# A change to a kernel

A Trainium2 kernel in Tile for eight cores. Each change is traced through the code before it is run; then its result is given, and at the end why.

## The inputs

From the reference program:

~~~python
D_MODEL = 1024
BATCH = 1
SEQ = 512
DEPTH = 2
N_MIXERS = 2
HEAD_DIM = 128
N_MAIN_HEADS = 12
N_MEM_HEADS = 4
N_MEM = 256
INNER = (N_MAIN_HEADS + N_MEM_HEADS) * HEAD_DIM
MAIN_W = N_MAIN_HEADS * HEAD_DIM
MEM_W = N_MEM_HEADS * HEAD_DIM
RET_KEY_DIM = HEAD_DIM // 2
BLOCK_Q = 128
RET_CHUNK = 128
ROPE_BASE = 10000.0
EPS = 1e-6
NEG = -1e30
FOX_IN = 3 * MAIN_W + N_MAIN_HEADS + MEM_W + INNER
RET_IN = 2 * N_MAIN_HEADS * RET_KEY_DIM + MAIN_W + MEM_W + INNER
N_FOX = len(range(0, DEPTH, N_MIXERS))
N_RET = len(range(1, DEPTH, N_MIXERS))
kernel_name = "fox_retention_interleaved_hybrid"
_drawn_inputs = setup_float32
def setup_float32(seed: int = 0) -> dict:
    key = jax.random.key(0)
    ks = jax.random.split(key, 10)
    f32 = jnp.float32
    x = jax.random.normal(ks[0], (BATCH, SEQ, D_MODEL), f32)
    mem = jax.random.normal(ks[1], (BATCH, N_MEM, D_MODEL), f32)
    norm_g = 1.0 + 0.02 * jax.random.normal(ks[2], (DEPTH, D_MODEL), f32)
    fox_w_in = jax.random.normal(ks[3], (N_FOX, D_MODEL, FOX_IN), f32) * D_MODEL ** -0.5
    fox_b_f = 3.0 + 0.5 * jax.random.normal(ks[4], (N_FOX, N_MAIN_HEADS), f32)
    ret_w_in = jax.random.normal(ks[5], (N_RET, D_MODEL, RET_IN), f32) * D_MODEL ** -0.5
    mem_norm_g = 1.0 + 0.02 * jax.random.normal(ks[6], (D_MODEL,), f32)
    w_mem_kv = jax.random.normal(ks[7], (DEPTH, D_MODEL, 2 * MEM_W), f32) * D_MODEL ** -0.5
    w_out = jax.random.normal(ks[8], (DEPTH, INNER, D_MODEL), f32) * INNER ** -0.5
    final_norm_g = 1.0 + 0.02 * jax.random.normal(ks[9], (D_MODEL,), f32)
    return {"x": x, "mem": mem, "norm_g": norm_g, "fox_w_in": fox_w_in, "fox_b_f": fox_b_f,
            "ret_w_in": ret_w_in, "mem_norm_g": mem_norm_g, "w_mem_kv": w_mem_kv,
            "w_out": w_out, "final_norm_g": final_norm_g}
def setup_float32(seed=0):
    import zlib
    import numpy as np
    out = dict(_drawn_inputs(seed))
    spreads = {}
    factors = {'norm_g': 2.703, 'mem_norm_g': 8.0, 'final_norm_g': 2.846}
    for name, (base, spread) in spreads.items():
        noise = np.random.default_rng([zlib.crc32(name.encode()), seed]).standard_normal(out[name].shape)
        drawn = base * np.exp(spread * noise) if base else spread * noise
        out[name] = __import__('jax').numpy.asarray(drawn.astype(out[name].dtype))
    for name, factor in factors.items():
        out[name] = (out[name] * factor).astype(out[name].dtype)
    return out
def setup_inputs():
    return {k: jnp.asarray(v).astype(jnp.bfloat16) for k, v in setup_float32(0).items()}
~~~

## The kernel

This version passes the check below. Parts that the changes do not touch are left out, as marked.

~~~python
import numpy as np
import concourse.bass as bass
from concourse import mybir
F = mybir.ActivationFunctionType
A = mybir.AluOpType
X = mybir.AxisListType.X
BF = mybir.dt.bfloat16
HF = mybir.dt.float16
F32 = mybir.dt.float32
ALL = [list(range(8))]
NH = 12
EPS = 1e-6
NEG = -1e30
CS = 64.0
def input_shard_spec():
    return {}
def _ret_tables():
    half = 32
    pos = np.arange(512, dtype=np.float64)
    inv = 1.0 / (10000.0 ** (np.arange(half) / half))
    ang = inv[:, None] * pos[None, :]
    cos = np.concatenate([np.cos(ang), np.cos(ang)], 0)
# ... lines 23 to 33 left out
def _sel_tables():
    sel = np.zeros((8, NH, 2, 128), np.float32)
    for pid in range(8):
        g, par = pid // 2, pid % 2
        sel[pid, 3 * g + 2 * par, 0] = CS
        sel[pid, 3 * g + 1, 1] = CS
    return sel
def _mask_tables():
    tab = np.zeros((2, 128, 1280), np.float32)
    r = np.arange(128)
    for p in range(2):
        rows = (p * 128 + r, (3 - p) * 128 + r)
        tab[p, :, 0:256] = np.where(np.arange(256)[None, :] <= rows[0][:, None], 0.0, NEG)
        tab[p, :, 256:512] = np.where(np.arange(256, 512)[None, :] <= rows[1][:, None], 0.0, NEG)
        for i, (jb, j) in enumerate(((0, 0), (0, 1), (1, 0), (1, 1), (2, 1), (3, 1))):
            tab[p, :, 512 + i * 128 : 640 + i * 128] = (jb * 128 + r)[:, None] <= rows[j][None, :]
    return tab
def kernel(tc, ins, outs):
# ... lines 52 to 60 left out
    perm_d = nc.inline_tensor(perm_np.astype(ml_dtypes.bfloat16), name="perm_tab")
    W1, W2, WKV, WO = ins["fox_w_in"], ins["ret_w_in"], ins["w_mem_kv"], ins["w_out"]
    with (
        tc.sbuf_pool(name="const", bufs=1) as cst,
        tc.sbuf_pool(name="work", bufs=1) as wk,
        tc.sbuf_pool(name="rot", bufs=3) as rot,
        tc.psum_pool(name="ps", bufs=2) as ps,
        tc.manual_schedule(engines={mybir.EngineType.PE, mybir.EngineType.Activation, mybir.EngineType.DVE}),
    ):
        LNEXP, SILU = "natural_log_exp_and_others", "silu_and_others"
        nc.scalar.preload_act_table_set(LNEXP)
        xT = wk.tile([128, 8, 512], BF, name="xT", tag="bigF")
        for a, b in ((0, 4), (4, 6), (6, 8)):
            nc.scalar.dma_start_transpose(out=xT[:, a:b, :], in_=ins["x"][0, :, 128 * a : 128 * b])
        wf = wk.tile([128, 8, NH], BF, name="wf")
        gst1 = cst.tile([16, 128], BF, name="gst1")
        gst2 = cst.tile([16, 128], BF, name="gst2")
        nc.sync.dma_start(out=gst1[:], in_=ins["norm_g"].rearrange("l (a p) -> (l a) p", p=128))
        nc.sync.dma_start(out=wf[:], in_=ins["fox_w_in"][0, :, 4608:4620].rearrange("(a p) c -> p a c", p=128))
        pid = nc.sync.partition_id()
        grp, par = pid // 2, pid % 2
        hm = grp * 3 + par * 2
        hs = grp * 3 + 1
        ppid = nc.tensor.partition_id()
        ppar = ppid % 2
        psel = (ppid // 2 + 1) // 2 % 2
        slot = (ppar * 128, 128 - ppar * 128)
        qrow = (ppar * 128, 384 - ppar * 128)
        def wtile(name, cols, tag=None):
            return wk.tile([128, 8, cols], BF, name=name, tag=tag or name)
        def wload(dst, src, off, n):
            nc.sync.dma_start(out=dst, in_=src[:, bass.ds(off, n)].rearrange("(a p) c -> p a c", p=128))
        bfc = cst.tile([NH, 1], BF, name="bfc")
# ... lines 94 to 104 left out
        mt = cst.tile([128, 1280], BF, name="mt")
        nc.sync.dma_start(out=mt[:], in_=mask_d[bass.ds(par, 1), :, :].rearrange("o p c -> (o p) c"))
        sel = cst.tile([NH, 2, 128], HF, name="sel")
        nc.sync.dma_start(out=sel[:], in_=sel_d[bass.ds(pid, 1), :, :, :].rearrange("o h a b -> (o h) a b"))
        mT = wk.tile([128, 8, 256], BF, name="mT")
# ... lines 110 to 112 left out
        wkm = [wtile(f"wkm{l}", 128) for l in range(2)]
        wvm = [wtile(f"wvm{l}", 128) for l in range(2)]
        wz1 = wtile("wz1", 256)
# ... lines 116 to 118 left out
        wz1c = wtile("wz1c", 128)
        wload(wz1c[:], W1[0], grp * 128 + Z1 + 1536, 128)
        xres = wk.tile([64, 1024], BF, name="xres")
        nc.sync.dma_start(out=xres[:], in_=ins["x"][0, bass.ds(pid * 64, 64), :])
        wo = [wk.tile([128, 2, 8, 1024], BF, name="wo0", tag="wo"), None]
        def woload(l):
            mainv = WO[l, 0:1536, :].rearrange("(g h p) c -> p g h c", p=128, h=3)
            wv = wo[l][:, 0, :, :].rearrange("p (g q) c -> p g q c", q=2)
            for q in range(2):
                nc.sync.dma_start(out=wv[:, :, q, :], in_=mainv[:, :, 2 * q, :])
            nc.sync.dma_start(out=wo[l][:, 1, 0:4, :], in_=mainv[:, :, 1, :])
            nc.sync.dma_start(out=wo[l][:, 1, 4:8, :], in_=WO[l, 1536:2048, :].rearrange("(r p) c -> p r c", p=128))
        woload(0)
        perm = cst.tile([128, 128], BF, name="perm")
        nc.sync.dma_start(out=perm[:], in_=perm_d[:, :])
        V2, K2, Q2, QM2, Z2 = 1536, 768, 0, 3072, 3584
        wq2 = wtile("wq2", 128)
        wk2 = wtile("wk2", 128)
        wload(wk2[:, :, 0:64], W2[0], hs * 64 + K2, 64)
        wload(wk2[:, :, 64:128], W2[0], hm * 64 + K2, 64)
        wload(wq2[:, :, 0:64], W2[0], hs * 64 + Q2, 64)
        wload(wq2[:, :, 64:128], W2[0], hm * 64 + Q2, 64)
        tabs = wk.tile([128, 4, 512], BF, name="tabs", tag="w4b")
        nc.sync.dma_start(out=tabs[0:64, :, :], in_=ret_d[bass.ds(hs, 1), :, :, :].rearrange("o p a b -> (o p) a b"))
        nc.sync.dma_start(out=tabs[64:128, :, :], in_=ret_d[bass.ds(hm, 1), :, :, :].rearrange("o p a b -> (o p) a b"))
        wload(wkm[1][:], WKV[1], grp * 128, 128)
        wload(wvm[1][:], WKV[1], grp * 128 + 512, 128)
        wz2 = wtile("wz2", 256)
        wz2c = wtile("wz2c", 128)
        wqm2 = wtile("wqm2", 128)
        wv2 = wtile("wv2", 256, "w4a")
        identf = cst.tile([128, 128], F32, name="identf")
        ident = cst.tile([128, 128], BF, name="ident")
        identh = cst.tile([128, 128], HF, name="identh")
        nmask = cst.tile([128, 128], BF, name="nmask")
        tri1 = cst.tile([128, 128], BF, name="tri1")
        ones_f = cst.tile([128, 128], F32, name="ones_f")
        ones_b = cst.tile([128, 512], BF, name="ones_b")
        epsc = cst.tile([128, 1], F32, name="epsc")
        nc.vector.memset(ones_b[:], 1.0)
        nc.vector.memset(epsc[:], EPS)
        onr = cst.tile([NH, 512], F32, name="onr")
        nc.gpsimd.memset(ones_f[:], 1.0)
        nc.gpsimd.affine_select(out=ident[:], in_=ones_f[:], pattern=[[-1, 128]], compare_op=A.is_equal, fill=0.0, base=0, channel_multiplier=1)
        nc.gpsimd.memset(nmask[:], 0.0)
        nc.gpsimd.affine_select(out=nmask[:], in_=nmask[:], pattern=[[-1, 128]], compare_op=A.is_ge, fill=NEG, base=0, channel_multiplier=1)
# ... lines 165 to 168 left out
        def warm(n, tag="s"):
            wm = ps.tile([128, 512], F32, name="warm", tag=tag)
            for i in range(n):
                nc.tensor.matmul(wm[:], ones_b[:, 0:128], ones_b[:], start=(i == 0), stop=(i == n - 1))
        warm(4)
        gcol = cst.tile([128, 32], F32, name="gcol")
        def gtrans(i, g):
            gps = ps.tile([128, 16], BF, name="gps", tag="proj")
            nc.tensor.transpose(gps[:], g[:], ident[0:16, 0:16])
            nc.vector.tensor_copy(out=gcol[:, 16 * i : 16 * i + 16], in_=gps[:])
        gtrans(0, gst1)
        warm(2)
        bfu = cst.tile([NH, 1], F32, name="bfu")
        def inv_rms(dst, ssq, n):
            p0 = ssq.shape[0]
            tmp = rot.tile([128, 512], F32, name="lnt", tag="t")
            w = ssq.shape[-1]
            nc.scalar.activation(out=tmp[0:p0, 0:w], in_=ssq, func=F.Ln, scale=1.0 / n, bias=epsc[0:p0, :])
            nc.scalar.activation(out=dst, in_=tmp[0:p0, 0:w], func=F.Exp, scale=-0.5)
        def bcast_mm(hl, cols, name):
            dst = ps.tile([128, 512], F32, name=name, tag="s")
            for b, c in enumerate(cols):
                for i, t in enumerate(hl):
                    nc.tensor.matmul(dst[:, b * 128 : (b + 1) * 128], t[:, bass.ds(c, 1)].to_broadcast([128, 128]), identh[:], start=(b == 0 and i == 0), stop=(b == len(cols) - 1 and i == 1))
            return dst
        def hilo_cols(col, nb, name):
            hi = cst.tile([128, 4], HF, name=name + "h")
            lo = cst.tile([128, 4], HF, name=name + "l")
            nc.vector.tensor_copy(out=hi[:, 0:nb], in_=col)
            nc.vector.tensor_tensor(out=lo[:, 0:nb], in0=col, in1=hi[:, 0:nb], op=A.subtract)
            return hi, lo
        xg = wk.tile([128, 8, 512], HF, name="xg")
        xsq = wk.tile([128, 8, 512], BF, name="xsq", tag="bigA")
        ssx = ps.tile([128, 4], F32, name="ssx", tag="s")
        for k0, k1 in ((0, 4), (4, 6), (6, 8)):
            for k in range(k0, k1):
                nc.vector.tensor_scalar(out=xg[:, k, :], in0=xT[:, k, :], scalar1=gcol[:, k : k + 1], scalar2=None, op0=A.mult)
            for k in range(k0, k1):
                if k % 2 == 0:
                    nc.scalar.square(out=xsq[:, k, :], in_=xT[:, k, :])
                else:
                    nc.vector.tensor_tensor(out=xsq[:, k, :], in0=xT[:, k, :], in1=xT[:, k, :], op=A.mult)
            for k in range(k0, k1):
                for b in range(4):
                    nc.tensor.matmul(ssx[:, b : b + 1], xsq[:, k, b * 128 : (b + 1) * 128], ones_b[:, 0:1], start=(k == 0 and b == 0), stop=(k == 7 and b == 3))
            if k1 < 8:
                warm(3 if k0 == 0 else 2, "proj")
        rstd1 = cst.tile([128, 4], F32, name="rstd1")
        inv_rms(rstd1[:], ssx[:], 1024.0)
        SC = 128.0 ** -0.5
        def proj_mm(wsl, rhs, n=512):
            p = ps.tile([128, 512], F32, name="pj", tag="proj")
            for k in range(8):
                nc.tensor.matmul(p[:, 0:n], wsl(k), rhs[:, k, 0:n], start=(k == 0), stop=(k == 7))
            return p
        rb1 = cst.tile([128, 512], F32, name="rb1")
        def evac_scaled(dst, p, sc):
            nc.vector.scalar_tensor_tensor(out=dst, in0=p[:], scalar=sc, in1=rb1[:], op0=A.mult, op1=A.mult)
        v1 = wk.tile([128, 4, 256], HF, name="v1")
        fsb = wk.tile([128, 4, NH], F32, name="fsb")
        fp = ps.tile([128, 4, NH], F32, name="fp", tag="o")
        for b in range(4):
            for k in range(8):
                nc.tensor.matmul(fp[:, b, :], xg[:, k, b * 128 : (b + 1) * 128], wf[:, k, :], start=(b == 0 and k == 0), stop=(b == 3 and k == 7))
        nc.vector.tensor_tensor(out=fsb[:], in0=fp[:], in1=rstd1[:].unsqueeze(2).to_broadcast([128, 4, NH]), op=A.mult)
        gtrans(1, gst2)
        nc.vector.tensor_copy(out=bfu[:], in_=bfc[:])
        fT = ps.tile([NH, 512], F32, name="fT", tag="o")
        for c in range(4):
            nc.tensor.matmul(fT[:, c * 128 : (c + 1) * 128], fsb[:, c, :], identf[:], is_transpose=True, start=(c == 0), stop=(c == 3))
        fab = wk.tile([NH, 512], F32, name="fab")
        fmn = wk.tile([NH, 512], F32, name="fmn")
        cneg = wk.tile([NH, 512], F32, name="cneg")
        for b in range(4):
            p = ps.tile([128, 512], F32, name="pv", tag=("proj", "pt")[b % 2])
            for k in range(8):
                nc.tensor.matmul(p[:, 0:256], xg[:, k, b * 128 : (b + 1) * 128], wv1[:, k, :], start=(k == 0), stop=(k == 7))
            if b == 0:
                hl = hilo_cols(rstd1[:], 4, "rb")
                rbp = bcast_mm(hl, range(4), "rbp")
                nc.scalar.activation(out=fab[:], in_=fT[:], func=F.Abs, bias=bfu[:])
                nc.scalar.activation(out=fab[:], in_=fab[:], func=F.Exp, scale=-1.0)
                nc.scalar.activation(out=fab[:], in_=fab[:], func=F.Ln, bias=1.0)
                nc.vector.tensor_scalar(out=fmn[:], in0=fT[:], scalar1=bfu[:], scalar2=0.0, op0=A.add, op1=A.min)
            nc.scalar.activation(out=v1[:, b, :], in_=p[:, 0:256], func=F.Copy, scale=rstd1[:, b : b + 1])
            if b == 1:
                nc.scalar.copy(out=rb1[:], in_=rbp[:])
        kT1 = wk.tile([128, 2, 512], HF, name="kT1")
        qT1 = wk.tile([128, 512], HF, name="qT1")
        qs1 = wk.tile([128, 256], HF, name="qs1")
        rb1s = cst.tile([128, 256], F32, name="rb1s")
        rsp = bcast_mm(hl, (ppar, 3 - ppar), "rsp")
        nc.scalar.copy(out=rb1s[:], in_=rsp[:, 0:256])
        nc.vector.tensor_tensor(out=fab[:], in0=fab[:], in1=fmn[:], op=A.subtract)
        nc.vector.tensor_tensor_scan(out=cneg[:], data0=onr[:], data1=fab[:], initial=0.0, op0=A.mult, op1=A.add)
        chi = wk.tile([NH, 512], HF, name="chi")
        clo = wk.tile([NH, 512], HF, name="clo")
        nc.vector.tensor_scalar(out=chi[:], in0=cneg[:], scalar1=1.0 / CS, scalar2=None, op0=A.mult)
        nc.vector.scalar_tensor_tensor(out=clo[:], in0=cneg[:], scalar=1.0 / CS, in1=chi[:], op0=A.mult, op1=A.subtract)
        pk = proj_mm(lambda k: wk1[:, k, bass.ds(slot[0], 128)], xg)
        evac_scaled(kT1[:, 0, :], pk, 1.0)
        pq = proj_mm(lambda k: wq1[:, k, bass.ds(slot[0], 128)], xg)
        evac_scaled(qT1[:], pq, SC)
        cb = wk.tile([128, 2, 512], F32, name="cb")
        for h in range(2):
            cp = ps.tile([128, 512], F32, name="cp", tag="pt")
            nc.tensor.matmul(cp[:], sel[:, h, :], chi[:], start=True, stop=False)
            nc.tensor.matmul(cp[:], sel[:, h, :], clo[:], start=False, stop=True)
            nc.scalar.copy(out=cb[:, h, :], in_=cp[:])
        class Fox:
            ps = 0.5
            def __init__(self, h, ib, vget, o, first, last):
                self.h, self.ib, self.nkb, self.vget, self.o, self.first, self.last = h, ib, ib + 1, vget, o, first, last
            def score(self):
                h, ib = self.h, self.ib
                n = self.nkb * 128
                s = ps.tile([128, 512], F32, name="s", tag="s")
# ... lines 286 to 292 left out
                t = rot.tile([128, 512], F32, name="t", tag="t")
                self.negm = rot.tile([128, 1], F32, name="negm", tag="negm")
                nc.vector.tensor_tensor_reduce(out=t[:, 0:n], in0=s[:, 0:n], in1=cb[:, h, 0:n], scale=-1.0, scalar=3e38, op0=A.add, op1=A.min, accum_out=self.negm[:])
                self.t, self.sgn = t, -1.0
            def exp(self):
                n = self.nkb * 128
                self.p = rot.tile([128, 512], HF, name="p", tag="p")
                self.rs = rot.tile([128, 1], F32, name="rs", tag="rs")
                nc.scalar.activation(out=self.p[:, 0:n], in_=self.t[:, 0:n], func=F.Exp, bias=self.negm[:], scale=self.sgn, accum_out=self.rs[:])
            def norm(self):
                n = self.nkb * 128
                ri = rot.tile([128, 1], F32, name="ri", tag="ri")
                nc.vector.reciprocal(out=ri[:], in_=self.rs[:])
                nc.vector.tensor_scalar(out=self.p[:, 0:n], in0=self.p[:, 0:n], scalar1=ri[:], scalar2=self.ps, op0=A.mult, op1=A.mult)
            def trans(self):
                pt = ps.tile([128, 4, 128], HF, name="pt", tag="pt")
                for kb in range(self.nkb):
                    nc.tensor.transpose(pt[:, kb, :], self.p[:, kb * 128 : (kb + 1) * 128], identh[:])
                self.pts = rot.tile([128, 4, 128], HF, name="pts", tag="pts")
                nc.scalar.copy(out=self.pts[:, 0 : self.nkb, :], in_=pt[:, 0 : self.nkb, :])
            def pv(self):
                for kb in range(self.nkb):
                    nc.tensor.matmul(self.o, self.vget(kb), self.pts[:, kb, :], start=(self.first and kb == 0), stop=(self.last and kb == self.nkb - 1))
        class Mem(Fox):
            def __init__(self, qmT, l, ib, o, first, last):
                self.qmT, self.l, self.ib, self.nkb, self.o, self.first, self.last = qmT, l, ib, 2, o, first, last
                self.vget = lambda kb: vm[l][:, kb, :]
                self.ps = 0.5 if l == 0 else 1.0
            def score(self):
                s = ps.tile([128, 512], F32, name="sm", tag="s")
                nc.tensor.matmul(s[:, 0:256], self.qmT[:, self.ib * 128 : (self.ib + 1) * 128], km[self.l][:], start=True, stop=True)
                self.negm = rot.tile([128, 1], F32, name="negmm", tag="negm")
                nc.vector.tensor_reduce(out=self.negm[:], in_=s[:, 0:256], axis=X, op=A.max, negate=True)
                self.t, self.sgn = s, 1.0
        def exchange(dst, src, inv, pat, stream):
            with tc.collective(replica_groups=ALL, shared_outs=[dst], sems=1, stream=stream) as cc:
                inc = cc.remote_dma_broadcast_einops(dst, src, remote_sem=cc.sems[0], **{inv: pat})
                cc.wait_inc(cc.sems[0], inc, acquire=[dst])
        def a2a(l, t, src):
            r = wk.tile([128, 8, 64], HF, name=f"orcv{l}{t}")
            exchange(r[:], src[:], "rearrange", "R p (S r) -> S p R r", f"a{t}")
            return r
        msq = wk.tile([128, 8, 256], BF, name="msq", tag="bigB")
        rbm = cst.tile([128, 256], F32, name="rbm")
        rstdm = cst.tile([128, 2], F32, name="rstdm")
        km = [wk.tile([128, 256], HF, name=f"km{l}") for l in range(2)]
        vm = [wk.tile([128, 2, 128], HF, name=f"vm{l}") for l in range(2)]
        mg = wk.tile([128, 8, 256], HF, name="mg")
        for i in range(2):
            nc.gpsimd.tensor_tensor(out=msq[:, 4 * i : 4 * i + 4, :], in0=mT[:, 4 * i : 4 * i + 4, :], in1=mT[:, 4 * i : 4 * i + 4, :], op=A.mult)
        for k in range(8):
            nc.gpsimd.tensor_scalar(out=mg[:, k, :], in0=mT[:, k, :], scalar1=gcol[:, 16 + k : 17 + k], scalar2=None, op0=A.mult)
        def mem_norm():
            ssm = ps.tile([128, 2], F32, name="ssm", tag="proj")
            for k in range(8):
                for b in range(2):
                    nc.tensor.matmul(ssm[:, b : b + 1], msq[:, k, b * 128 : (b + 1) * 128], ones_b[:, 0:1], start=(k == 0 and b == 0), stop=(k == 7 and b == 1))
            inv_rms(rstdm[:], ssm[:], 1024.0)
            nc.scalar.preload_act_table_set("exp_and_others")
        hlm = []
        def mem_col_a():
            hlm.extend(hilo_cols(rstdm[:], 2, "rbm"))
        def mem_col():
            rbmp = bcast_mm(hlm, range(2), "rbmp")
            nc.scalar.copy(out=rbm[:], in_=rbmp[:, 0:256])
        def mem_k(l):
            p = proj_mm(lambda k: wkm[l][:, k, :], mg, 256)
            nc.vector.tensor_tensor(out=km[l][:], in0=p[:, 0:256], in1=rbm[:], op=A.mult)
        def mem_v(l):
            p = ps.tile([128, 2, 128], F32, name="pvm", tag="proj")
            for b in range(2):
                for k in range(8):
                    nc.tensor.matmul(p[:, b, :], mg[:, k, b * 128 : (b + 1) * 128], wvm[l][:, k, :], start=(b == 0 and k == 0), stop=(b == 1 and k == 7))
            nc.vector.tensor_tensor(out=vm[l][:], in0=p[:], in1=rstdm[:].unsqueeze(2).to_broadcast([128, 2, 128]), op=A.mult)
        def halves(w, rhs):
            st = {}
            def lo():
                st["p"] = ps.tile([128, 512], F32, name="pj", tag="proj")
                for k in range(4):
                    nc.tensor.matmul(st["p"][:], w(k), rhs[:, k, :], start=(k == 0), stop=False)
            def hi():
                for k in range(4, 8):
                    nc.tensor.matmul(st["p"][:], w(k), rhs[:, k, :], start=False, stop=(k == 7))
            return lo, hi, st
        def sel_mm(p, c0, w, rhs, first, last):
            for k in range(8):
                for j in range(2):
                    nc.tensor.matmul(p[:, c0 + j * 128 : c0 + (j + 1) * 128], w(k), rhs(k, qrow[j]), start=(first and k == 0 and j == 0), stop=(last and k == 7 and j == 1))
        def xsel(k, r):
            return xg[:, k, bass.ds(r, 128)]
        qm1 = wk.tile([128, 256], HF, name="qm1")
        gt1 = wk.tile([128, 2, 512], HF, name="gt1")
        def gate_act(i, p, rb, n):
            z = rot.tile([128, 512], HF, name="z", tag="z")
            for c in range(0, 512, n):
                nc.vector.tensor_tensor(out=z[:, c : c + n], in0=p[:, c : c + n], in1=rb[:], op=A.mult)
            t = rot.tile([128, 512], HF, name="zt", tag="zt")
            nc.scalar.activation(out=t[:], in_=z[:], func=F.Tanh, scale=0.5)
            nc.vector.scalar_tensor_tensor(out=gt1[:, i, :], in0=t[:], scalar=1.0, in1=z[:], op0=A.add, op1=A.mult)
        om = ps.tile([128, 512], F32, name="om", tag="o")
        ox = ps.tile([128, 512], F32, name="ox", tag="o")
        osnd = [wk.tile([128, 512], HF, name=f"osnd{t}", tag=f"osnd{t}") for t in range(3)]
        rcv0 = [None, None, None]
        def send0(t):
            if t == 0:
                nc.vector.tensor_tensor(out=osnd[0][:], in0=om[:], in1=gt1[:, 0, :], op=A.mult)
            else:
                c = (t - 1) * 256
                for x in range(2):
                    nc.vector.tensor_tensor(
                        out=osnd[t][:].rearrange("p (j x r) -> p j x r", j=2, x=2)[:, :, x, :],
                        in0=ox[:, c : c + 256].rearrange("p (j r) -> p j r", j=2),
                        in1=gt1[:, 1, c : c + 256].rearrange("p (j r) -> p j r", j=2),
                        op=A.mult,
                    )
            rcv0[t] = a2a(0, t, osnd[t])
        blocks = [Fox(0, ib, lambda kb: v1[:, kb, bass.ds(slot[0], 128)], om[:, ib * 128 : (ib + 1) * 128], ib == 0, ib == 3) for ib in range(4)]
        blocks += [Fox(1, 2 * j + 1, lambda kb: v1[:, kb, bass.ds(slot[1], 128)], ox[:, j * 128 : (j + 1) * 128], j == 0, False) for j in range(2)]
        blocks += [Mem(qm1, 0, j, ox[:, 256 + j * 128 : 384 + j * 128], False, j == 1) for j in range(2)]
        class out_proj:
            def __init__(self, l, rcv, residual, half_done):
                self.l, self.rcv, self.residual, self.half_done, self.px = l, rcv, residual, half_done, [None, None]
            def begin(self, i):
                p = self.px[i] = ps.tile([128, 4, 64], F32, name=f"px{self.l}{i}", tag="proj")
                self.residual(i, p)
            def main(self, i):
                p = self.px[i]
                for c in range(4):
                    for R in range(8):
                        nc.tensor.matmul(p[:, c, :], wo[self.l][:, 0, R, (4 * i + c) * 128 : (4 * i + c + 1) * 128], self.rcv[0][:, R, :], start=False, stop=False)
            def part(self, i, t, last):
                p = self.px[i]
                for c in range(4):
                    for g in range(4):
                        nc.tensor.matmul(p[:, c, :], wo[self.l][:, 1, 4 * t + g, (4 * i + c) * 128 : (4 * i + c + 1) * 128], self.rcv[1 + t][:, bass.ds(psel + 2 * g, 1), :].rearrange("p a r -> p (a r)"), start=False, stop=(last and c == 3 and g == 3))
            def rest(self, t0):
                for i in range(2):
                    self.part(i, t0, False)
                for i in range(2):
                    self.part(i, 1 - t0, True)
                    self.half_done(i, self.px[i])
        x1 = wk.tile([128, 8, 64], F32, name="x1")
        x1g = wk.tile([128, 8, 64], HF, name="x1g")
        sq1 = wk.tile([128, 8, 64], BF, name="sq1")
        ss1c = []
        def res0(i, p):
            for c in range(4):
                nc.tensor.matmul(p[:, c, :], xres[:, (4 * i + c) * 128 : (4 * i + c + 1) * 128], ident[0:64, 0:64], start=(c == 0), stop=False)
        def done0(i, p):
            cs = slice(4 * i, 4 * i + 4)
            nc.scalar.square(out=sq1[:, cs, :], in_=p[:])
            if i == 1:
                ss1 = ps.tile([128, 64], F32, name="ss1", tag="s")
                ss1c.append(ss1)
                for c in range(8):
                    nc.tensor.matmul(ss1[:], ones_b[:, 0:128], sq1[:, c, :], start=(c == 0), stop=(c == 7))
            nc.vector.tensor_tensor(out=x1g[:, cs, :], in0=p[:], in1=gcol[:, 8 + 4 * i : 12 + 4 * i].unsqueeze(2).to_broadcast([128, 4, 64]), op=A.mult)
        px0 = out_proj(0, rcv0, res0, done0)
        ks_lo, ks_hi, ks = halves(lambda k: wk1[:, k, bass.ds(slot[1], 128)], xg)
        zm_lo, zm_hi, zm = halves(lambda k: wz1[:, k, bass.ds(slot[0], 128)], xg)
        sp_ = {}
        def sel_proj(key, w, c0=0, first=True, last=True):
            def f():
                if first:
                    sp_[key] = ps.tile([128, 512], F32, name="psel", tag="proj")
                sel_mm(sp_[key], c0, w, xsel, first, last)
            return f
        def evac_sel(key, dst):
            return lambda: nc.vector.scalar_tensor_tensor(out=dst[:], in0=sp_[key][:, 0:256], scalar=SC, in1=rb1s[:], op0=A.mult, op1=A.mult)
        pre = {
            0: [mem_col_a],
            1: [evac_sel("q", qs1)],
            2: [evac_sel("m", qm1)],
            6: [lambda: gate_act(1, sp_["z"], rb1s, 256)],
            8: [lambda: gate_act(0, zm["p"], rb1, 512), lambda: send0(0)],
        }
        fill = {
            -2: [mem_norm, ks_lo],
            -1: [ks_hi, lambda: evac_scaled(kT1[:, 1, :], ks["p"], 1.0)],
            0: [sel_proj("q", lambda k: wq1[:, k, bass.ds(slot[1], 128)])],
            1: [sel_proj("m", lambda k: wqm1[:, k, :]), mem_col],
            2: [lambda: mem_k(0)],
            3: [lambda: mem_v(0)],
            4: [sel_proj("z", lambda k: wz1[:, k, bass.ds(slot[1], 128)], 0, True, False)],
            5: [sel_proj("z", lambda k: wz1c[:, k, :], 256, False, True)],
            6: [zm_lo],
            7: [zm_hi],
            8: [lambda: mem_k(1)],
        }
        nb = len(blocks)
        for i in range(-2, nb + 1):
# ... lines 484 to 494 left out
                blocks[i - 1].pv()
            for f in fill.get(i, ()):
                f()
        nc.gpsimd.tensor_copy(out=wz2[0:1, 0, 0:1], in_=gt1[0:1, 0, 0:1])
        wload(wz2[:], W2[0], (grp * 3 + par) * 128 + Z2, 256)
        nc.scalar.preload_act_table_set(LNEXP)
        send0(1)
        send0(2)
        nc.gpsimd.tensor_copy(out=wz2c[0:1, 0, 0:1], in_=osnd[2][0:1, 0:1])
        wload(wz2c[:], W2[0], grp * 128 + Z2 + 1536, 128)
        wload(wqm2[:], W2[0], grp * 128 + QM2, 128)
        mem_v(1)
        px0.begin(0)
        px0.begin(1)
        px0.main(0)
        px0.main(1)
        px0.rest(0)
        px = px0.px
        ss1 = ss1c[0]
        warm(18)
        rb2 = cst.tile([128, 64], HF, name="rb2")
        inv_rms(rb2[:], ss1[:], 1024.0)
        h2s = wk.tile([128, 8, 64], HF, name="h2s")
        nc.vector.tensor_tensor(out=h2s[:], in0=x1g[:], in1=rb2[:].unsqueeze(1).to_broadcast([128, 8, 64]), op=A.mult)
        h2 = wk.tile([128, 8, 8, 64], HF, name="h2", tag="bigA")
        exchange(h2[:], h2s[:], "repeat", "R p k r -> S p k R r", "h")
        nc.scalar.preload_act_table_set(SILU)
        for i in range(2):
            nc.vector.tensor_copy(out=x1[:, 4 * i : 4 * i + 4, :], in_=px[i][:])
        wo[1] = wk.tile([128, 2, 8, 1024], BF, name="wo1", tag="wo")
        nc.gpsimd.tensor_copy(out=wo[1][0:1, 0:2, 0:8, 0:1], in_=h2[0:1, 0:2, :, 0:1])
        nc.gpsimd.tensor_copy(out=wv2[0:1, 0, 0:1], in_=h2[0:1, 0, 0, 0:1])
        wload(wv2[:], W2[0], (grp * 3 + par) * 128 + V2, 256)
        woload(1)
        def proj2(w, off=0):
            p = ps.tile([128, 512], F32, name="pj2", tag="proj")
            for k in range(8):
                nc.tensor.matmul(p[:], w[:, k, bass.ds(off, 128)], h2[:, k, :, :].rearrange("p a b -> p (a b)"), start=(k == 0), stop=(k == 7))
            return p
        v2 = wk.tile([128, 4, 256], BF, name="v2")
        qr = wk.tile([128, 512], BF, name="qr")
        kr = wk.tile([128, 512], BF, name="kr")
        qm2 = wk.tile([128, 256], HF, name="qm2")
        gt2 = wk.tile([128, 2, 512], HF, name="gt2")
        def rot_a(w, ti):
            p = proj2(w)
            raw = rot.tile([128, 512], BF, name="raw", tag="z")
            nc.scalar.copy(out=raw[:], in_=p[:])
            a = rot.tile([128, 512], BF, name="ra", tag="zt")
            nc.vector.tensor_tensor(out=a[:], in0=raw[:], in1=tabs[:, ti, :], op=A.mult)
            return raw, a
        def rot_b(ra, dst, ti):
            raw, a = ra
            sw = ps.tile([128, 512], F32, name="sw", tag="s")
            nc.tensor.matmul(sw[:], perm[:], raw[:], start=True, stop=True)
            b_ = rot.tile([128, 512], BF, name="rbb", tag="sqx")
            nc.vector.tensor_tensor(out=b_[:], in0=sw[:], in1=tabs[:, ti + 1, :], op=A.mult)
            nc.vector.tensor_tensor(out=dst[:], in0=a[:], in1=b_[:], op=A.add)
        rk = rot_a(wk2, 2)
        nc.scalar.activation(out=gt2[:, 0, :], in_=proj2(wz2, slot[0])[:], func=F.Silu)
        rot_b(rk, kr, 2)
        rq = rot_a(wq2, 0)
        def hsel(k, r):
            return h2[:, k, :, :].rearrange("p a b -> p (a b)")[:, bass.ds(r, 128)]
        p = ps.tile([128, 512], F32, name="pzx", tag="proj")
        sel_mm(p, 0, lambda k: wz2[:, k, bass.ds(slot[1], 128)], hsel, True, False)
        sel_mm(p, 256, lambda k: wz2c[:, k, :], hsel, False, True)
        nc.scalar.activation(out=gt2[:, 1, :], in_=p[:], func=F.Silu)
        nc.scalar.preload_act_table_set(LNEXP)
        rot_b(rq, qr, 0)
        p = ps.tile([128, 512], F32, name="pqm", tag="proj")
        sel_mm(p, 0, lambda k: wqm2[:, k, :], hsel, True, True)
        nc.scalar.mul(qm2[:], p[:, 0:256], SC)
        def v2_block(b):
            p = ps.tile([128, 512], F32, name="pv2", tag="proj")
            for k in range(8):
                nc.tensor.matmul(p[:, 0:256], h2[:, k, 2 * b : 2 * b + 2, :].rearrange("p a b -> p (a b)"), wv2[:, k, :], start=(k == 0), stop=(k == 7))
            nc.scalar.copy(out=v2[:, b, :], in_=p[:, 0:256])
        osnd2 = [wk.tile([128, 512], HF, name=f"osndb{t}", tag=f"osnd{t}") for t in range(3)]
        o2 = [ps.tile([128, 512], F32, name=f"o2{h}", tag="o") for h in range(2)]
        prt = {}
        def ret_s(jb):
            c0 = jb * 128
            s = ps.tile([128, 512], F32, name="s2", tag="pt")
            nc.tensor.matmul(s[:, c0:512], kr[64:128, c0 : c0 + 128], qr[64:128, c0:512], start=True, stop=True)
            pr = rot.tile([128, 512], BF, name="pr", tag=f"pr{jb}", bufs=1)
            nc.vector.tensor_tensor(out=pr[:, c0 : c0 + 128], in0=s[:, c0 : c0 + 128], in1=tri1[:], op=A.mult)
            if jb < 3:
                nc.vector.tensor_copy(out=pr[:, c0 + 128 : 512], in_=s[:, c0 + 128 : 512])
            prt[jb] = pr
        def ret_pv(jb):
            c0 = jb * 128
            nc.tensor.matmul(o2[0][:, c0:512], v2[:, jb, bass.ds(slot[0], 128)], prt[jb][:, c0:512], start=(jb == 0), stop=(jb == 3))
        def ret_ss(half):
            blks = ((0, 0), (0, 1), (1, 0), (1, 1)) if half == 0 else ((2, 1), (3, 1))
            n = 128 * len(blks)
            s = ps.tile([128, 512], F32, name="s3", tag="pt")
            for i, (jb, j) in enumerate(blks):
                nc.tensor.matmul(s[:, i * 128 : (i + 1) * 128], kr[0:64, jb * 128 : (jb + 1) * 128], qr[0:64, bass.ds(qrow[j], 128)], start=(i == 0), stop=(i == len(blks) - 1))
            pr = rot.tile([128, 512], BF, name="prs", tag=f"prs{half}", bufs=1)
            nc.vector.tensor_tensor(out=pr[:, 0:n], in0=s[:, 0:n], in1=mt[:, 512 + 512 * half : 512 + 512 * half + n], op=A.mult)
            prt["s", half] = pr
        def ret_spv():
            for jb in range(4):
                rhs = prt["s", jb // 2][:, 256 * jb : 256 * jb + 256] if jb < 2 else prt["s", 1][:, (jb - 2) * 128 : (jb - 1) * 128]
                nc.tensor.matmul(o2[1][:, (0 if jb < 2 else 128) : 256], v2[:, jb, bass.ds(slot[1], 128)], rhs, start=(jb == 0), stop=(jb == 3))
        sqt, ogt = {}, {}
        RN = (512, 256)
        def ret_sq(h):
            sqt[h] = rot.tile([128, 512], BF, name="sq2", tag="sqx")
            nc.scalar.square(out=sqt[h][:, 0 : RN[h]], in_=o2[h][:, 0 : RN[h]])
        def ret_gate(h):
            ogt[h] = rot.tile([128, 512], BF, name="og", tag="z")
            nc.vector.tensor_tensor(out=ogt[h][:, 0 : RN[h]], in0=o2[h][:, 0 : RN[h]], in1=gt2[:, h, 0 : RN[h]], op=A.mult)
        def dup(t):
            return [osnd2[t][:].rearrange("p (j x r) -> p j x r", j=2, x=2)[:, :, x, :] for x in range(2)]
        def two(ap):
            return ap.rearrange("p (j r) -> p j r", j=2)
        def ret_fin(h):
            n = RN[h]
            sp = ps.tile([128, 512], F32, name="sp2", tag="s")
            nc.tensor.matmul(sp[:, 0:n], ones_b[:, 0:128], sqt[h][:, 0:n], start=True, stop=True)
            fb = rot.tile([128, 512], BF, name="fb", tag="zt")
            inv_rms(fb[:, 0:n], sp[:, 0:n], 128.0)
            if h == 0:
                nc.vector.tensor_tensor(out=osnd2[0][:], in0=ogt[0][:], in1=fb[:], op=A.mult)
            else:
                for d in dup(1):
                    nc.vector.tensor_tensor(out=d, in0=two(ogt[1][:, 0:n]), in1=two(fb[:, 0:n]), op=A.mult)
        oxm = [None]
        mb = [Mem(qm2, 1, j, None, j == 0, j == 1) for j in range(2)]
        def mem_pv(j):
            if j == 0:
                oxm[0] = ps.tile([128, 512], F32, name="oxm", tag="proj")
            mb[j].o = oxm[0][:, j * 128 : (j + 1) * 128]
            mb[j].pv()
        def mem_score(i):
            mb[i].score()
            mb[i].exp()
# ... lines 634 to 667 left out
        x2g = wk.tile([128, 8, 64], BF, name="x2g")
        sq3 = wk.tile([128, 8, 64], BF, name="sq3")
        ss3 = ps.tile([64, 1], F32, name="ss3", tag="s")
        tps = [ps.tile([64, 4, 128], BF, name=f"tps{i}", tag="pt") for i in range(2)]
        def res1(i, p):
            nc.tensor.matmul(p[:], identf[:], x1[:, 4 * i : 4 * i + 4, :], start=True, stop=False)
        def done1(i, p):
            cs = slice(4 * i, 4 * i + 4)
            nc.scalar.square(out=sq3[:, cs, :], in_=p[:])
            nc.vector.tensor_tensor(out=x2g[:, cs, :], in0=p[:], in1=gcol[:, 24 + 4 * i : 28 + 4 * i].unsqueeze(2).to_broadcast([128, 4, 64]), op=A.mult)
            if i == 1:
                for c in range(8):
                    nc.tensor.matmul(ss3[:], sq3[:, c, :], ones_b[:, 0:1], start=(c == 0), stop=(c == 7))
                for c in range(8):
                    nc.tensor.transpose(tps[c // 4][:, c % 4, :], x2g[:, c, :], ident[:])
# ... lines 683 to 693 left out
        rf = cst.tile([64, 1], F32, name="rf")
        inv_rms(rf[:], ss3[:], 1024.0)
        fin = wk.tile([64, 1024], BF, name="fin")
# ... lines 697 to 699 left out
        fr = wk.tile([64, 8, 1024], BF, name="fr", tag="bigF")
# ... lines 701 to 703 left out
~~~

## The check

Each version is built for the chip and then run in the instruction-level simulator with its race detector on. The run must end, and the outputs must be finite and agree with the reference within bounds. A version can fail by a data race, a semaphore race, a deadlock, NaN or inf, wrong values, a read of memory that it has not written, or a refusal by the build. The simulator fills memory that was never written with NaN and refuses most reads of bytes that still belong to an earlier tile. Tile gives a tile its slot at its first write; tiles of one tag take their slots in the order in which the code first writes them, while other ready work may be reordered; a deadlock over slots is found when the kernel is built.

## Change 1, to the kernel above

~~~diff
--- before.py
+++ after.py
@@ -70,7 +70,7 @@
         LNEXP, SILU = "natural_log_exp_and_others", "silu_and_others"
         nc.scalar.preload_act_table_set(LNEXP)
         xT = wk.tile([128, 8, 512], BF, name="xT", tag="bigF")
-        for a, b in ((0, 4), (4, 6), (6, 8)):
+        for a, b in ((0, 4), (4, 8)):
             nc.scalar.dma_start_transpose(out=xT[:, a:b, :], in_=ins["x"][0, :, 128 * a : 128 * b])
         wf = wk.tile([128, 8, NH], BF, name="wf")
         gst1 = cst.tile([16, 128], BF, name="gst1")
@@ -142,7 +142,6 @@
         nc.sync.dma_start(out=tabs[0:64, :, :], in_=ret_d[bass.ds(hs, 1), :, :, :].rearrange("o p a b -> (o p) a b"))
         nc.sync.dma_start(out=tabs[64:128, :, :], in_=ret_d[bass.ds(hm, 1), :, :, :].rearrange("o p a b -> (o p) a b"))
         wload(wkm[1][:], WKV[1], grp * 128, 128)
-        wload(wvm[1][:], WKV[1], grp * 128 + 512, 128)
         wz2 = wtile("wz2", 256)
         wz2c = wtile("wz2c", 128)
         wqm2 = wtile("wqm2", 128)
@@ -200,7 +199,7 @@
         xg = wk.tile([128, 8, 512], HF, name="xg")
         xsq = wk.tile([128, 8, 512], BF, name="xsq", tag="bigA")
         ssx = ps.tile([128, 4], F32, name="ssx", tag="s")
-        for k0, k1 in ((0, 4), (4, 6), (6, 8)):
+        for k0, k1 in ((0, 4), (4, 8)):
             for k in range(k0, k1):
                 nc.vector.tensor_scalar(out=xg[:, k, :], in0=xT[:, k, :], scalar1=gcol[:, k : k + 1], scalar2=None, op0=A.mult)
             for k in range(k0, k1):
@@ -212,7 +211,7 @@
                 for b in range(4):
                     nc.tensor.matmul(ssx[:, b : b + 1], xsq[:, k, b * 128 : (b + 1) * 128], ones_b[:, 0:1], start=(k == 0 and b == 0), stop=(k == 7 and b == 3))
             if k1 < 8:
-                warm(3 if k0 == 0 else 2, "proj")
+                warm(4, "proj")
         rstd1 = cst.tile([128, 4], F32, name="rstd1")
         inv_rms(rstd1[:], ssx[:], 1024.0)
         SC = 128.0 ** -0.5
@@ -355,11 +354,13 @@
         def mem_col():
             rbmp = bcast_mm(hlm, range(2), "rbmp")
             nc.scalar.copy(out=rbm[:], in_=rbmp[:, 0:256])
-        def mem_k(l):
-            p = proj_mm(lambda k: wkm[l][:, k, :], mg, 256)
+        def mem_k(l, tag="proj"):
+            p = ps.tile([128, 512], F32, name="pkm", tag=tag)
+            for k in range(8):
+                nc.tensor.matmul(p[:, 0:256], wkm[l][:, k, :], mg[:, k, :], start=(k == 0), stop=(k == 7))
             nc.vector.tensor_tensor(out=km[l][:], in0=p[:, 0:256], in1=rbm[:], op=A.mult)
-        def mem_v(l):
-            p = ps.tile([128, 2, 128], F32, name="pvm", tag="proj")
+        def mem_v(l, tag="proj"):
+            p = ps.tile([128, 2, 128], F32, name="pvm", tag=tag)
             for b in range(2):
                 for k in range(8):
                     nc.tensor.matmul(p[:, b, :], mg[:, k, b * 128 : (b + 1) * 128], wvm[l][:, k, :], start=(b == 0 and k == 0), stop=(b == 1 and k == 7))
@@ -425,28 +426,18 @@
                 for c in range(4):
                     for g in range(4):
                         nc.tensor.matmul(p[:, c, :], wo[self.l][:, 1, 4 * t + g, (4 * i + c) * 128 : (4 * i + c + 1) * 128], self.rcv[1 + t][:, bass.ds(psel + 2 * g, 1), :].rearrange("p a r -> p (a r)"), start=False, stop=(last and c == 3 and g == 3))
-            def rest(self, t0):
-                for i in range(2):
-                    self.part(i, t0, False)
-                for i in range(2):
-                    self.part(i, 1 - t0, True)
-                    self.half_done(i, self.px[i])
         x1 = wk.tile([128, 8, 64], F32, name="x1")
-        x1g = wk.tile([128, 8, 64], HF, name="x1g")
+        x1g = [wk.tile([128, 4, 64], HF, name=f"x1g{i}") for i in range(2)]
         sq1 = wk.tile([128, 8, 64], BF, name="sq1")
-        ss1c = []
+        h2 = [wk.tile([128, 4, 8, 64], HF, name=f"h2{i}") for i in range(2)]
         def res0(i, p):
             for c in range(4):
                 nc.tensor.matmul(p[:, c, :], xres[:, (4 * i + c) * 128 : (4 * i + c + 1) * 128], ident[0:64, 0:64], start=(c == 0), stop=False)
         def done0(i, p):
             cs = slice(4 * i, 4 * i + 4)
+            nc.vector.tensor_tensor(out=x1g[i][:], in0=p[:], in1=gcol[:, 8 + 4 * i : 12 + 4 * i].unsqueeze(2).to_broadcast([128, 4, 64]), op=A.mult)
+            exchange(h2[i][:], x1g[i][:], "repeat", "R p k r -> S p k R r", f"h{i}")
             nc.scalar.square(out=sq1[:, cs, :], in_=p[:])
-            if i == 1:
-                ss1 = ps.tile([128, 64], F32, name="ss1", tag="s")
-                ss1c.append(ss1)
-                for c in range(8):
-                    nc.tensor.matmul(ss1[:], ones_b[:, 0:128], sq1[:, c, :], start=(c == 0), stop=(c == 7))
-            nc.vector.tensor_tensor(out=x1g[:, cs, :], in0=p[:], in1=gcol[:, 8 + 4 * i : 12 + 4 * i].unsqueeze(2).to_broadcast([128, 4, 64]), op=A.mult)
         px0 = out_proj(0, rcv0, res0, done0)
         ks_lo, ks_hi, ks = halves(lambda k: wk1[:, k, bass.ds(slot[1], 128)], xg)
         zm_lo, zm_hi, zm = halves(lambda k: wz1[:, k, bass.ds(slot[0], 128)], xg)
@@ -463,8 +454,8 @@
             0: [mem_col_a],
             1: [evac_sel("q", qs1)],
             2: [evac_sel("m", qm1)],
-            6: [lambda: gate_act(1, sp_["z"], rb1s, 256)],
-            8: [lambda: gate_act(0, zm["p"], rb1, 512), lambda: send0(0)],
+            6: [lambda: gate_act(0, zm["p"], rb1, 512), lambda: send0(0)],
+            8: [lambda: gate_act(1, sp_["z"], rb1s, 256)],
         }
         fill = {
             -2: [mem_norm, ks_lo],
@@ -473,11 +464,10 @@
             1: [sel_proj("m", lambda k: wqm1[:, k, :]), mem_col],
             2: [lambda: mem_k(0)],
             3: [lambda: mem_v(0)],
-            4: [sel_proj("z", lambda k: wz1[:, k, bass.ds(slot[1], 128)], 0, True, False)],
-            5: [sel_proj("z", lambda k: wz1c[:, k, :], 256, False, True)],
-            6: [zm_lo],
-            7: [zm_hi],
-            8: [lambda: mem_k(1)],
+            4: [zm_lo],
+            5: [zm_hi],
+            6: [sel_proj("z", lambda k: wz1[:, k, bass.ds(slot[1], 128)], 0, True, False)],
+            7: [sel_proj("z", lambda k: wz1c[:, k, :], 256, False, True)],
         }
         nb = len(blocks)
         for i in range(-2, nb + 1):
@@ -495,51 +485,59 @@
                 blocks[i - 1].pv()
             for f in fill.get(i, ()):
                 f()
-        nc.gpsimd.tensor_copy(out=wz2[0:1, 0, 0:1], in_=gt1[0:1, 0, 0:1])
+        nc.scalar.preload_act_table_set(LNEXP)
+        nc.gpsimd.tensor_copy(out=wvm[1][0:1, 0, 0:1], in_=osnd[0][0:1, 0:1])
+        wload(wvm[1][:], WKV[1], grp * 128 + 512, 128)
+        nc.gpsimd.tensor_copy(out=wz2[0:1, 0, 0:1], in_=osnd[0][0:1, 0:1])
         wload(wz2[:], W2[0], (grp * 3 + par) * 128 + Z2, 256)
-        nc.scalar.preload_act_table_set(LNEXP)
         send0(1)
         send0(2)
         nc.gpsimd.tensor_copy(out=wz2c[0:1, 0, 0:1], in_=osnd[2][0:1, 0:1])
         wload(wz2c[:], W2[0], grp * 128 + Z2 + 1536, 128)
         wload(wqm2[:], W2[0], grp * 128 + QM2, 128)
-        mem_v(1)
         px0.begin(0)
         px0.begin(1)
         px0.main(0)
         px0.main(1)
-        px0.rest(0)
+        for i in range(2):
+            px0.part(i, 0, False)
+            px0.part(i, 1, True)
+            done0(i, px0.px[i])
         px = px0.px
-        ss1 = ss1c[0]
-        warm(18)
+        ss1 = ps.tile([128, 64], F32, name="ss1", tag="s")
+        for c in range(8):
+            nc.tensor.matmul(ss1[:], ones_b[:, 0:128], sq1[:, c, :], start=(c == 0), stop=(c == 7))
         rb2 = cst.tile([128, 64], HF, name="rb2")
         inv_rms(rb2[:], ss1[:], 1024.0)
-        h2s = wk.tile([128, 8, 64], HF, name="h2s")
-        nc.vector.tensor_tensor(out=h2s[:], in0=x1g[:], in1=rb2[:].unsqueeze(1).to_broadcast([128, 8, 64]), op=A.mult)
-        h2 = wk.tile([128, 8, 8, 64], HF, name="h2", tag="bigA")
-        exchange(h2[:], h2s[:], "repeat", "R p k r -> S p k R r", "h")
+        rbr = wk.tile([128, 8, 64], HF, name="rbr")
+        exchange(rbr[:], rb2[:], "repeat", "R p r -> S p R r", "r")
+        for i in range(2):
+            nc.scalar.copy(out=x1[:, 4 * i : 4 * i + 4, :], in_=px[i][:])
         nc.scalar.preload_act_table_set(SILU)
-        for i in range(2):
-            nc.vector.tensor_copy(out=x1[:, 4 * i : 4 * i + 4, :], in_=px[i][:])
+        mem_k(1, "pt")
+        mem_v(1, "pt")
+        warm(4)
         wo[1] = wk.tile([128, 2, 8, 1024], BF, name="wo1", tag="wo")
-        nc.gpsimd.tensor_copy(out=wo[1][0:1, 0:2, 0:8, 0:1], in_=h2[0:1, 0:2, :, 0:1])
-        nc.gpsimd.tensor_copy(out=wv2[0:1, 0, 0:1], in_=h2[0:1, 0, 0, 0:1])
+        nc.gpsimd.tensor_copy(out=wv2[0:1, 0, 0:1], in_=h2[1][0:1, 0, 0, 0:1])
+        nc.gpsimd.tensor_copy(out=wo[1][0:1, 0:2, 0:8, 0:1], in_=h2[1][0:1, 0:2, :, 0:1])
         wload(wv2[:], W2[0], (grp * 3 + par) * 128 + V2, 256)
         woload(1)
-        def proj2(w, off=0):
-            p = ps.tile([128, 512], F32, name="pj2", tag="proj")
-            for k in range(8):
-                nc.tensor.matmul(p[:], w[:, k, bass.ds(off, 128)], h2[:, k, :, :].rearrange("p a b -> p (a b)"), start=(k == 0), stop=(k == 7))
-            return p
+        def hk(k):
+            return h2[k // 4][:, k % 4, :, :].rearrange("p a b -> p (a b)")
+        rbf = rbr[:].rearrange("p a b -> p (a b)")
+        rbk = wk.tile([128, 512], F32, name="rbk")
+        rb2s = wk.tile([128, 256], F32, name="rb2s")
+        def proj2(p, w, ks, off=0):
+            for k in ks:
+                nc.tensor.matmul(p[:], w[:, k, bass.ds(off, 128)], hk(k), start=(k == 0), stop=(k == 7))
         v2 = wk.tile([128, 4, 256], BF, name="v2")
         qr = wk.tile([128, 512], BF, name="qr")
         kr = wk.tile([128, 512], BF, name="kr")
         qm2 = wk.tile([128, 256], HF, name="qm2")
         gt2 = wk.tile([128, 2, 512], HF, name="gt2")
-        def rot_a(w, ti):
-            p = proj2(w)
+        def rot_a(p, rb, ti):
             raw = rot.tile([128, 512], BF, name="raw", tag="z")
-            nc.scalar.copy(out=raw[:], in_=p[:])
+            nc.vector.tensor_tensor(out=raw[:], in0=p[:], in1=rb, op=A.mult)
             a = rot.tile([128, 512], BF, name="ra", tag="zt")
             nc.vector.tensor_tensor(out=a[:], in0=raw[:], in1=tabs[:, ti, :], op=A.mult)
             return raw, a
@@ -550,25 +548,42 @@
             b_ = rot.tile([128, 512], BF, name="rbb", tag="sqx")
             nc.vector.tensor_tensor(out=b_[:], in0=sw[:], in1=tabs[:, ti + 1, :], op=A.mult)
             nc.vector.tensor_tensor(out=dst[:], in0=a[:], in1=b_[:], op=A.add)
-        rk = rot_a(wk2, 2)
-        nc.scalar.activation(out=gt2[:, 0, :], in_=proj2(wz2, slot[0])[:], func=F.Silu)
+        def hsel(k, r):
+            return hk(k)[:, bass.ds(r, 128)]
+        def gate2(i, p, rb, n):
+            z = rot.tile([128, 512], HF, name="z2", tag="p")
+            for c in range(0, 512, n):
+                nc.vector.tensor_tensor(out=z[:, c : c + n], in0=p[:, c : c + n], in1=rb, op=A.mult)
+            nc.scalar.activation(out=gt2[:, i, :], in_=z[:], func=F.Silu)
+        pkq = [ps.tile([128, 512], F32, name=f"pkq{i}", tag="proj") for i in range(2)]
+        proj2(pkq[0], wk2, range(4))
+        proj2(pkq[1], wq2, range(4))
+        proj2(pkq[0], wk2, range(4, 8))
+        rbs = ps.tile([128, 256], F32, name="rbs", tag="s")
+        for j in range(2):
+            nc.tensor.matmul(rbs[:, j * 128 : (j + 1) * 128], identh[:], rbf[:, bass.ds(qrow[j], 128)], start=(j == 0), stop=(j == 1))
+        nc.vector.tensor_tensor(out=rbk[:], in0=rbf, in1=rbf, op=A.mult)
+        rk = rot_a(pkq[0], rbk[:], 2)
+        proj2(pkq[1], wq2, range(4, 8))
+        rq = rot_a(pkq[1], rbf, 0)
+        nc.scalar.copy(out=rb2s[:], in_=rbs[:])
+        pz = ps.tile([128, 512], F32, name="pz", tag="proj")
+        proj2(pz, wz2, range(8), slot[0])
         rot_b(rk, kr, 2)
-        rq = rot_a(wq2, 0)
-        def hsel(k, r):
-            return h2[:, k, :, :].rearrange("p a b -> p (a b)")[:, bass.ds(r, 128)]
+        gate2(0, pz, rbf, 512)
         p = ps.tile([128, 512], F32, name="pzx", tag="proj")
         sel_mm(p, 0, lambda k: wz2[:, k, bass.ds(slot[1], 128)], hsel, True, False)
+        rot_b(rq, qr, 0)
         sel_mm(p, 256, lambda k: wz2c[:, k, :], hsel, False, True)
-        nc.scalar.activation(out=gt2[:, 1, :], in_=p[:], func=F.Silu)
+        gate2(1, p, rb2s[:], 256)
         nc.scalar.preload_act_table_set(LNEXP)
-        rot_b(rq, qr, 0)
         p = ps.tile([128, 512], F32, name="pqm", tag="proj")
         sel_mm(p, 0, lambda k: wqm2[:, k, :], hsel, True, True)
-        nc.scalar.mul(qm2[:], p[:, 0:256], SC)
+        nc.vector.scalar_tensor_tensor(out=qm2[:], in0=p[:, 0:256], scalar=SC, in1=rb2s[:], op0=A.mult, op1=A.mult)
         def v2_block(b):
             p = ps.tile([128, 512], F32, name="pv2", tag="proj")
             for k in range(8):
-                nc.tensor.matmul(p[:, 0:256], h2[:, k, 2 * b : 2 * b + 2, :].rearrange("p a b -> p (a b)"), wv2[:, k, :], start=(k == 0), stop=(k == 7))
+                nc.tensor.matmul(p[:, 0:256], hk(k)[:, b * 128 : (b + 1) * 128], wv2[:, k, :], start=(k == 0), stop=(k == 7))
             nc.scalar.copy(out=v2[:, b, :], in_=p[:, 0:256])
         osnd2 = [wk.tile([128, 512], HF, name=f"osndb{t}", tag=f"osnd{t}") for t in range(3)]
         o2 = [ps.tile([128, 512], F32, name=f"o2{h}", tag="o") for h in range(2)]
~~~

### Trace

1. The hunks, in order.
   - `xT` loads in two transposes, and the `xg`/`ssx` loop follows with `warm(4, "proj")`.
   - `wvm[1]` loads later.
   - `mem_k`/`mem_v` take a PSUM tag.
   - `rest` goes. `x1g` becomes two [128,4,64] tiles. `h2` becomes two [128,4,8,64] tiles without `tag="bigA"`. `done0` sends unnormalised halves on streams `h0`, `h1`.
   - `pre`/`fill` swap the two gates.
   - `ss1` moves out, and `rb2` is sent into `rbr` on stream `r`. `x1` is copied on ScalarE, and `mem_k(1)`, `mem_v(1)` use "pt".
   - `rbk`, `rb2s`, `rbs`, `hk`, `proj2(p, ...)` and `gate2` are new. Scaling moves after the projections.

2. Transposes: (0,4) and (4,8) cover all eight k. `start` falls at k=0,b=0 and `stop` at k=7,b=3. The warm tile is once-written scratch in "proj". Closed.

3. Gate order. `zm_lo` is at fill 4, `zm_hi` at fill 5, and `gate_act(0, zm["p"], ...)` at pre 6. `z` columns 0-255 are at fill 6, 256-511 at fill 7, and gate 1 at pre 8. Is `om` complete at pre 6? Blocks 0 to 3 feed it, and the printed `blocks[i - 1].pv()` puts block 3 at i=4. The first part of the loop's body is left out, but that line is printed. Both gates still precede the LNEXP preload, so Tanh keeps its table set.

4. Does `wvm[1]` have a writer before `mem_v(1)`? A one-element copy from `osnd[0]`, then `wload(wvm[1][:], ...)`, both precede it. `osnd[0]` is written by `send0(0)` at pre 8's predecessor, pre 6. Tile orders the overlapping writes. `wz2` likewise.

5. PSUM "proj", two slots. `zm` is released by gate 0 and `z` by gate 1, then `px00` and `px01` take them. Each px group has `start` at c=0 of `res0`, and `stop` at `part(i, 1, True)`, c=3, g=3. After the squares, products and `x1` copies, `pkq[0]` and `pkq[1]` take the slots. `pz` needs `pkq[0]` back: its reader is `rot_a(pkq[0], ...)`, which needs `proj2(pkq[0], wk2, range(4, 8))`, earlier on PE. `pzx` needs `pkq[1]`, read by `rq`, whose matmuls precede `pz`. `pqm` needs `pz`, read by `gate2(0, ...)`. On VectorE that gate waits behind `rot_b(rk, ...)`, whose `sw` matmul is issued before `pzx`. No cycle.

6. PSUM "s": `ss1`, warm, `rbs`, `sw`, `sw`. `rbs` is read by the `rb2s` copy, and `ss1` by `inv_rms`. "pt" takes `mem_k(1)` then `mem_v(1)`, each evacuated on VectorE. The Trainium skill says a `first_mm` clears bits over its whole bank; here every open group sits in its own tile, and two live tiles never share a bank, so the interleaved `pkq` halves survive.

7. Values. K gets `rbk = rb*rb` and V gets none, while Q gets `rb`. Retention is linear in K and V at the same token, and K sits on key columns: k·rb·rb times v equals (k·rb)(v·rb). `qm2` gets SC·rb on selected rows, in the j order of `qrow`; `rbs` writes those same rows through `identh`. `gate2(1)` takes `p` in two halves of 256 columns, each against `rb2s`, matching `sel_mm` at 0 and 256. `rb2` holds the same values on every partition because `ones_b` sums all channels. fp16 holds x·g. Values close.

8. Operands: each VectorE op has at most one PSUM input (`p[:]` with `rbf`, `rbk` or `rb2s` in SBUF). The `rbs` matmul has fp16 on both sides. Legal.

9. Does the removed `rest` have another caller? The layer-1 tail (lines 634 to 667 and 683 to 693) is left out, so this stays undecided.

10. Space. Growth in bytes per partition: `h2` leaves the 8192-byte bigA slot, which `xsq` still needs, +8192; `rbr` +1024; `rbk` +2048; `rb2s` +1024; `h2s` -1024. Total +11264. Is there room?
   Work pool before: bigF 16384 (`fr`), wf 192, mT 4096, wkm+wvm 8192, wz1+wz1c 6144, xres 2048, wo 32768, wq2+wk2 4096, w4b 4096, wz2+wz2c+wqm2 8192, w4a 4096, xg 8192, bigA 8192, v1+fsb 2240, fab/fmn/cneg 6144, kT1/qT1/qs1 3584, chi/clo 2048, cb 4096, layer-0 orcv 3072, bigB 4096, km+vm 2048, mg 4096, qm1+gt1 2560, osnd 3072, x1/x1g/sq1 4096, h2s 1024, v2/qr/kr/qm2/gt2 6656, x2g/sq3/fin 4096. Sum 159616.
   Rot: t 6144; z, zt, sqx, p, pts 15360; pr 4096; prs 2048; small ones about 288. Sum 27936.
   Const: mt 2560, onr 2048, rb1 2048, rb1s and rbm 2048, ones_b 1024, the rest about 3904. Sum 13632.
   Printed total before: 201184. After: 212448.

11. The Trainium skill gives about 208 KiB usable on trn2, 212992 bytes. The printed tiles alone leave a few hundred bytes. Tiles used but declared in left-out lines come on top. `wqm1` (128 columns by its use) would be 2048. Of `wq1`, `wk1` and `wv1` (256 columns each), live together, at most two can sit in the single slots w4a and w4b, so a third would need 4096 more unless it shares another printed tag. Layer 1's receive tiles, if made by `a2a`, are 3072. With those, before: 210400, inside by 2592; after: 221664, over by 8672. Any one of the three exceeds that. The uncertainty lies in the unseen tags and in the word "about" in the limit.

12. Weighing: slots, order, operands and algebra close. The riskiest new access for a pass would be remote writes into `h2[i]` while peers still work; `shared_outs=[dst]`, `acquire=[dst]` and fresh slots cover it. The space sum does not close: giving `h2` its own 8192 bytes beside `xsq` most likely exceeds the partition, and the build would meet that before anything runs. The forecast is a build refusal for lack of SBUF.

Verdict before the run: the build refuses it (chance of passing: 42 in 100).

### Result

The version was refused by the build.

~~~text
ValueError: Not enough space for pool "rot" with 27.28125 kb per partition, max_allocated=0 in MemoryType.SB. There was 18.65625 kb per partition left
Pool allocated at kernel.py:86
~~~

## Trying a fix

Steps 10 and 11 found it. The message's 27.28125 kb is step 10's "rot" sum, 27936 bytes; 18.65625 kb were left, so 8832 bytes are missing. `h2` must return to dead slots (8192), and `rbk` must take `fab`'s slot (2048), since `h2` alone falls 640 short.

~~~diff
--- before.py
+++ after.py
@@ -236,5 +236,5 @@
         for c in range(4):
             nc.tensor.matmul(fT[:, c * 128 : (c + 1) * 128], fsb[:, c, :], identf[:], is_transpose=True, start=(c == 0), stop=(c == 3))
-        fab = wk.tile([NH, 512], F32, name="fab")
+        fab = wk.tile([NH, 512], F32, name="fab", tag="fabk")
         fmn = wk.tile([NH, 512], F32, name="fmn")
         cneg = wk.tile([NH, 512], F32, name="cneg")
@@ -430,5 +430,5 @@
         x1g = [wk.tile([128, 4, 64], HF, name=f"x1g{i}") for i in range(2)]
         sq1 = wk.tile([128, 8, 64], BF, name="sq1")
-        h2 = [wk.tile([128, 4, 8, 64], HF, name=f"h2{i}") for i in range(2)]
+        h2 = [wk.tile([128, 4, 8, 64], HF, name=f"h2{i}", tag=("bigA", "bigF")[i]) for i in range(2)]
         def res0(i, p):
             for c in range(4):
@@ -526,5 +526,5 @@
             return h2[k // 4][:, k % 4, :, :].rearrange("p a b -> p (a b)")
         rbf = rbr[:].rearrange("p a b -> p (a b)")
-        rbk = wk.tile([128, 512], F32, name="rbk")
+        rbk = wk.tile([128, 512], F32, name="rbk", tag="fabk")
         rb2s = wk.tile([128, 256], F32, name="rb2s")
         def proj2(p, w, ks, off=0):
~~~

The patch frees 10240 bytes against 8832 missing, leaving 1408. `xsq` and `xT` are last read before `done0`; `fr` is first written after the last `v2_block`; `fab` ends at the scan, before `rbk`. So no slot wait should close a cycle. The new risk is remote writes into reused slots, which the old `h2` over `xsq` already had. The rest is that the refusal may have hidden a race or a wrong value in the new exchanges. A pass is more likely than not. Chance of passing: 82 in 100.

The patched version passed the check.

The run confirms that the pools now fit and that the reused slots bring no race or wrong value in the check; the patched version was not run on a chip. The patch cures the fault and keeps the change whole. "`rbk` must take `fab`'s slot" is too strong: with `h2` moved, `rb2s` (1024 bytes) in a dead slot such as `rb1s`'s also covers the missing 640. That the last `v2_block` comes before `fr` rests on left-out calls.

## Why change 1 failed

The rule comes from the language and the message: tiles of one tag share slots, a tile given no tag goes by its name, so a new name takes a slot of its own, and the pools have to fit together in one partition. Before the change `tag="bigA"` protected these lines: `h2` took the slot that `xsq` had finished with and added nothing.

On a chip. The build refuses this version, so no program exists and nothing reaches a chip.

The trace in hindsight. The forecast was right, and so was its cause; steps 10 and 11 decided it. The printed tiles of step 10 alone stay a few hundred bytes inside about 208 KiB. Its rot sum and its growth of 11264 recount, so the earlier kernel had 2432 bytes to spare.

Step 2 is false in "once-written scratch": `warm(4, "proj")` writes that tile with four matmuls.

Step 11 is false by 160 bytes: "inside by 2592" is 2432 and "over by 8672" is 8832. It rested on guessed sizes for left-out tiles (9216 bytes) and on "about 208 KiB". Taking 212992 as the limit, the message implies 9376 unseen bytes.

The refusal settles that all the tiles together, printed and unseen, exceed the limit; it gives neither the sizes and tags of the unseen tiles nor the limit itself. Step 9's question about `rest` is settled by the patched version: it does not bring `rest` back and it passed, so no left-out line that runs calls it. No second fault showed.

To carry over. When a change splits a tile or drops its tag, check whether the old slot survives for another tile, and add up every untagged addition against the bytes the pools have left, small tiles padded as the build pads them.
